# A change to a kernel

A Trainium2 kernel in raw Bass. Each change is traced through the code before it is run; then its result is given, and at the end why.

## The inputs

From the reference program:

~~~python
D_MODEL = 1024
BATCH = 1
SEQ = 256
DEPTH = 2
DEC_BATCH = 8
DEC_SEQ = 4
PAST_LEN = 1024
PAGE_SIZE = 128
N_HEADS = 8
N_KV = 2
HEAD_DIM = 64
GROUP = N_HEADS // N_KV
CMP_LEN = 32
CMP_STRIDE = 16
SEL_BLOCK = 64
N_SEL = 16
WINDOW = 512
Q_BLOCK = 128
ROPE_THETA = 10000.0
SSM_HEADS = 8
SSM_HEAD_DIM = 64
SSM_INNER = SSM_HEADS * SSM_HEAD_DIM
SSM_GROUPS = 2
SSM_STATE = 64
SSM_CONV = 4
SSM_CONV_DIM = SSM_INNER + 2 * SSM_GROUPS * SSM_STATE
SSM_CHUNK = 128
SC_DIM = 512
SC_WIDTH = 3
N_BRANCH = 3
BRANCH_DIM = 512
D_FF = 2816
N_EXPERTS = 8
TOP_K = 2
D_FF_EXPERT = 3584
N_DENSE = (DEPTH + 1) // 2
N_MOE = DEPTH // 2
EPS = 1e-6
NEG_INF = -1e30
FORCED_SCORE = 1e4
Q_DIM = N_HEADS * HEAD_DIM
KV_DIM = N_KV * HEAD_DIM
SPLITS = (Q_DIM, 6 * KV_DIM, 3 * N_HEADS, SSM_INNER, SSM_CONV_DIM, SSM_HEADS, SC_DIM, SC_DIM, SC_DIM, N_BRANCH * D_MODEL)
IN_DIM = sum(SPLITS)
kernel_name = 'nsa_ssd_shortconv_gated_hybrid_step'
~~~

The reference program's inputs, by name, type and shape:

~~~text
x_prompt: float32 [1, 256, 1024]
x_sample: float32 [8, 4, 1024]
cache_nsa_pages: float32 [2, 80, 128, 4, 2, 64]
cache_nsa_window: float32 [2, 8, 512, 2, 2, 64]
state_ssm: float32 [2, 8, 8, 64, 64]
state_ssm_conv: float32 [2, 8, 3, 768]
state_shortconv: float32 [2, 8, 2, 512]
page_table: int32 [8, 8]
norm_mix: float32 [2, 1024]
w_in: float32 [2, 1024, 7200]
q_norm: float32 [2, 64]
k_norm: float32 [2, 3, 64]
w_cmp: float32 [2, 2, 32, 64, 64]
ssm_conv_w: float32 [2, 4, 768]
ssm_conv_b: float32 [2, 768]
ssm_dt_bias: float32 [2, 8]
ssm_a_log: float32 [2, 8]
ssm_d: float32 [2, 8]
ssm_norm: float32 [2, 512]
sc_conv_w: float32 [2, 3, 512]
w_branch: float32 [2, 3, 512, 1024]
w_out: float32 [2, 1024, 1024]
norm_ffn: float32 [2, 1024]
ffn_w_gate: float32 [1, 1024, 2816]
ffn_w_up: float32 [1, 1024, 2816]
ffn_w_down: float32 [1, 2816, 1024]
moe_router: float32 [1, 1024, 8]
moe_w_gate: float32 [1, 8, 1024, 3584]
moe_w_up: float32 [1, 8, 1024, 3584]
moe_w_down: float32 [1, 8, 3584, 1024]
~~~

## The kernel

This version passes the check below. Parts that the changes do not touch are left out, as marked.

~~~python
import math
from contextlib import ExitStack
import numpy as np
import concourse.bass as bass
from concourse import mybir
D, DEPTH = 1024, 2
TP, NB, TD = 256, 8, 4
TS = NB * TD
T = TP + TS
PAST, PAGE, WIN = 1024, 128, 512
NPG = PAST // PAGE
NH, NKV, HD, GRP = 8, 2, 64, 4
STRIDE, NCS, NCP = 16, 63, 15
SEL, NMID = 64, 14
SSMI, SSMN, XBC, SC = 512, 64, 768, 512
FF, FE, NE = 2816, 3584, 8
EPS, NEG = 1e-6, -1e30
P = 128
KD = D // P
HALF = NB // 2
BPS = 16
RING = 6
MARKS = 32
CAP = 96
UNROLL = 4
MAX_PASSES = -(-(NE + 2 * (TP + NB * TD) // (CAP + 1)) // UNROLL) * UNROLL
SLOTF = BPS * P
NQKV = 10
REST = ([("x", j) for j in range(6)] + [("z", j) for j in range(4)] + [(k, j) for j in range(4) for k in "ch"]
        + [("b", j) for j in range(4)])
NREST = len(REST)
EARLY = 3
UNIT_REST = [None if n in (3, 6, 9) else EARLY + n - n // 3 for n in range(12)]
CMP1_UNIT = 3
MERGE = [(br, m) for br in (0, 2, 1) for m in range(KD)]
GROUPS = [range(u, u + 2) for u in range(0, 2 * KD, 2)] + [range(u, u + 4) for u in range(2 * KD, 3 * KD, 4)]
NCMPB = 16
CPG = PAGE // STRIDE
JP = STRIDE // 2
MIX_BLOCKS = NQKV * KD + 2 * NCMPB + NREST * KD + 3 * KD * KD + 12 * KD + KD * KD
NFD, NFE = FF // P, FE // P
FFN_BLOCKS = NFD * 3 * KD
EXP_BLOCKS = NFE * 3 * KD
LAYER_SLOT = [0, (MIX_BLOCKS + FFN_BLOCKS) // BPS]
PRE_SLOTS = (2 * MIX_BLOCKS + FFN_BLOCKS) // BPS
EXP_SLOTS = EXP_BLOCKS // BPS
N_SLOTS = PRE_SLOTS + NE * EXP_SLOTS
assert (MIX_BLOCKS % BPS, FFN_BLOCKS % BPS, EXP_BLOCKS % BPS, EXP_SLOTS % RING) == (0, 0, 0, 0)
MORE = (MAX_PASSES - NE) // UNROLL
TILES = [(0, 128), (128, 128), (256, 32)]
NCHUNK = 3
QT = 32
FCH = 4 * P
GU_A = [[(0, 0), (1, 0), (2, 0), (0, 1)], [(1, 1), (2, 1), (0, 2), (1, 2)], [(2, 2), (0, 3), (1, 3), (2, 3)]]
GU_B = [[(0, 4), (1, 4), (2, 4), (0, 5)], [(1, 5), (2, 5), (0, 6), (1, 6)]]
GU_LAST = (2, 6)
F_A = 4 * FCH
F_B = FE - F_A
DN_A = [(0, 0), (1, 0), (2, 0), (0, 512)]
DN_B = [(1, 512), (1, 768), (2, 512), (2, 768)]
def constants():
    c = {}
    eye = np.eye(P, dtype=np.float32)
    i = np.arange(P)
    c["eps"] = np.full((P, 1), EPS, np.float32)
    c["zero"] = np.zeros((P, 1), np.float32)
    c["ident"] = eye
    c["ones"] = np.ones((P, P), np.float32)
    c["head_ones"] = (i[:, None] // HD == i[None, :] // HD).astype(np.float32)
    rot = np.zeros((P, P), np.float32)
    for m in range(P):
        if m % HD < HD // 2:
            rot[m + HD // 2, m] = -1.0
        else:
            rot[m - HD // 2, m] = 1.0
    c["rot"] = rot
    row_b, row_g, row_r, row_t = i // 32, i // 16 % 2, i // 4 % 4, i % 4
    grp = row_b * 8 + row_g * 4 + row_t
    c["group_sum"] = (grp[:, None] == grp[None, :]).astype(np.float32)
    half = HD // 2
    inv = np.exp(np.float32(-math.log(10000.0)) * np.arange(half, dtype=np.float32) / np.float32(half)).astype(np.float32)
    pos = np.concatenate([np.arange(TP), PAST + np.tile(np.arange(TD), NB)]).astype(np.float32)
    ang = (pos[None, :] * inv[i % half][:, None]).astype(np.float32)
    c["cos"], c["sin"] = np.cos(ang).astype(np.float32), np.sin(ang).astype(np.float32)
    c["causal0"] = np.where(i[None, :] <= i[:, None], 0, NEG).astype(np.float32)
    c["causal1"] = np.where(np.arange(TP)[None, :] <= i[:, None] + P, 0, NEG).astype(np.float32)
    end = np.arange(NCP) * STRIDE + 31
    qp = i[:, None] + P * np.arange(2)[None, :]
    vis = end[None, None, :] <= qp[:, :, None]
    c["cmp_mask"] = np.where(vis, 0, NEG).astype(np.float32).reshape(P, -1)
    c["cmp_any"] = vis.any(-1).astype(np.float32)
    tb, tt = np.arange(TS) // TD, np.arange(TS) % TD
    new = [np.where((tb[None, :] == (row_b + HALF * h)[:, None]) & (tt[None, :] <= row_t[:, None]), 0, NEG) for h in range(2)]
    c["new_mask"] = np.concatenate(new, 1).astype(np.float32)
    c["win_mask"] = np.where(np.arange(TD)[None, :] > row_t[:, None], 0, NEG).astype(np.float32)
    c["blk_idx"] = np.broadcast_to(np.arange(1, NMID + 1, dtype=np.float32), (P, NMID))
    c["upto0"] = (i[:, None] <= i[None, :]).astype(np.float32)
    c["decay_mask0"] = ((1 - c["upto0"]) * NEG).astype(np.float32)
    same = tb[:, None] == tb[None, :]
    up = np.zeros((P, TS), np.float32)
    up[:TS] = same & (tt[:, None] <= tt[None, :])
    c["upto2"] = up
    c["decay_mask2"] = ((1 - up) * NEG).astype(np.float32)
    sb = np.zeros((P, TS), np.float32)
    sb[:TS] = same
    c["same2"] = sb
    bc = np.zeros((P, NB), np.float32)
    bc[:TS] = tb[:, None] == np.arange(NB)[None, :]
    c["in_batch"] = bc
    c["iota"] = np.broadcast_to(np.arange(4 * CAP, dtype=np.float32), (P, 4 * CAP))
    c["before"] = (i[:, None] < i[None, :]).astype(np.float32)
    c["exp_rank"] = np.broadcast_to(NE - np.arange(NE, dtype=np.float32), (P, NE))
    sel = np.zeros((P, 12, P), np.float32)
    for br in range(3):
        for r in range(GRP):
            for g in range(NKV):
                sel[(g * GRP + r) * 3 + br, br * GRP + r, g * HD:(g + 1) * HD] = 1
    c["gate_sel"] = sel.reshape(P, -1)
    return c
CONST = constants()
# ... lines 121 to 124 left out
N_CONST = _n
FIRST_CONST = CONST_AT["ones"][0] + CONST_AT["ones"][1]
PAR = {"norm_mix": KD, "norm_ffn": KD, "qk_norm": 7, "conv_w": 4 * 6, "conv_b": 6, "ssm_d": 4, "ssm_norm": 4,
# ... lines 128 to 130 left out
    PAR_AT[_k] = (_n, _v)
    _n += _v
N_PAR = _n
XBCW = 3 + TP + NB * (3 + TD)
SCW = 2 + TP + NB * (2 + TD)
def build(nc, xT_in, consts, params, wstream, page_table, cmp_pages, slc_pages, win_kT, win_v, win_rows,
          ssm_in, conv_in, sc_in, y_out, kv_out, win_out, ssm_p_out, ssm_s_out, conv_out, sc_out):
    f32, i32 = mybir.dt.float32, mybir.dt.int32
    ALU, ACT, AX = mybir.AluOpType, mybir.ActivationFunctionType, mybir.AxisListType
    V, A = nc.vector, nc.scalar
    with ExitStack() as ctx:
        def sb(name, cols, dt=f32):
            return ctx.enter_context(nc.sbuf_tensor(name, [P, cols], dt))
        def sem(name):
            return ctx.enter_context(nc.semaphore(name))
        xT_ = sb("xT", KD * T)
        xn_ = sb("xn", KD * T)
# ... lines 148 to 155 left out
        std = sb("std", T)
        mark = sb("mark", 2 * MARKS)
        REG = 12100
        reg = sb("phase_region", REG)
        ptab = sb("ptab", NB * NPG, i32)
        passes = sb("passes", 3 * 16, i32)
        def view(t, off, *dims):
            n = int(np.prod(dims))
            ap = t[:, off:off + n]
            if len(dims) == 2:
                ap = ap.rearrange("p (a b) -> p a b", b=dims[1])
            elif len(dims) == 3:
                ap = ap.rearrange("p (a b c) -> p a b c", b=dims[1], c=dims[2])
            elif len(dims) == 4:
                ap = ap.rearrange("p (a b c d) -> p a b c d", b=dims[1], c=dims[2], d=dims[3])
            return ap
# ... lines 172 to 174 left out
            def __init__(self, at):
                self.at = at
            def __call__(self, *dims):
                ap = view(reg, self.at, *dims)
                self.at += int(np.prod(dims))
                assert self.at <= REG, self.at
                return ap
# ... lines 182 to 245 left out
        def gate_buffer(u):
            return early_gates[:, u, :] if u < 4 else tmp[:, 4 + u % 4, :]
        rf = Region(0)
        h = rf(NFD, T)
        gs_ = rf(2, T)
        rm = Region(0)
        xtok = rm(3, D)
        he = rm(NFE, CAP)
        xe = rm(KD, CAP)
        pick, pickw = rm(3, CAP), rm(3, CAP)
        spread = rm(T)
        yS = rm(D)
        sg = rm(3, FCH)
        hq = [view(tmp_, r * FCH, FCH) for r in range(4)] + [view(oN_, 0, FCH), view(oN_, FCH, P)]
# ... lines 260 to 264 left out
        def C(name, rows=P):
            a, n = CONST_AT[name]
            return cst[0:rows, a:a + n]
        def PR(l, name, i=0, n=1):
            a, _ = PAR_AT[name]
            a += l * N_PAR + i
            return par[:, a:a + n]
        def bc(ap, axis, n):
            a = ap.unsqueeze(axis)
            shape = list(a.shape)
            shape[axis] = n
            return a.to_broadcast(shape)
        psum = [ctx.enter_context(nc.psum_tensor(f"bank{i}", [P, 512], f32)) for i in range(8)]
# ... lines 278 to 282 left out
        names = ("const_in tables_in x_in ptab_in sq_ready xn_ready x_ready small_ready gates_ready qkv_ready qksq_ready "
                 "qk_normed qk_ready vtok_ready vcT_ready vc_ready smax exp_ready pt_ready otok_ready "
                 "qbd_ready scmax sc_exp pc_ready ptc_ready ssmax ss_exp pts_ready orow_ready gT_ready attn_done "
                 "st_in xbcc_raw xbcc_ready cols_ready spa sp_exp ea_ready dD_ready eb_ready seg_ready dec_exp "
                 "dec_ready tl_sub tl_ready cp_ready xdt_ready btok_ready h_ready bm_ready y_ready ysq_ready "
                 "oS_ready part_sum merged_ready cnt_ready pick_ready table_ready zero_ready "
                 "re_sub re_exp kv_done hp_done hs_done cc_done win_done dve_chain act_chain zeroed y_done "
                 "oC_ready hs_in kxk_ready kxv_ready").split()
        S = {n: sem(n) for n in names}
        use_of = {}
        moe_base = [0]
        MOE_USES = 32
        assert MOE_USES % 8 == 0
        def filled(key, it=None):
            u = use_of[key]
            n = u // 8 + 1
            return bank_full[u % 8], n if it is None else it * (MOE_USES // 8) + n
        def released(key, it=None, back=0):
            u = use_of[key]
            n = u // 8 + 1 - back * (MOE_USES // 8)
            return bank_free[u % 8], n if it is None else it * (MOE_USES // 8) + n
        def bank_of(key):
            return psum[use_of[key] % 8]
        def free(key):
            return bank_free[use_of[key] % 8]
        FILLS = [(l, hf, what) for l in range(DEPTH) for hf, what in (
# ... lines 309 to 315 left out
        def page_slot(f):
            return 4096 * fill_at[f][0]
        UNITS = [(g, qt, br) for g in range(NKV) for qt in range(2) for br in range(3)]
        block = ctx.enter_context(nc.Block())
        @block.tensor
        def _(pe):
# ... lines 322 to 324 left out
            def bank(key):
                u = uses[0]
                uses[0] += 1
                use_of[key] = u
                if u >= 8:
                    pe.wait_ge(bank_free[u % 8], u // 8)
                return psum[u % 8], bank_full[u % 8]
            def wblock():
                n = blk[0]
                blk[0] += 1
                s, o = divmod(n, BPS)
                release = None
                if s != last_slot[0]:
                    pe.wait_ge(w_full[s % RING], 16 * (s // RING + 1))
                    if s > 0:
                        release = w_free[(s - 1) % RING]
                    last_slot[0] = s
                a = (s % RING) * SLOTF + o * P
                return wring[:, a:a + P], release
            def product(key, n, rhs, width=T, w=wblock):
                ps, done = bank(key)
                for k in range(n):
                    wb, release = w()
                    mm = nc.tensor.matmul(ps[:, 0:width], wb, rhs(k), start=(k == 0), stop=(k == n - 1))
                    if release is not None:
                        mm.then_inc(release, 1)
                mm.then_inc(done, 1)
            def column_sum(key, n, lhs, rhs):
                ps, done = bank(key)
                for k in range(n):
                    mm = nc.tensor.matmul(ps[:, 0:T], lhs, rhs(k), start=(k == 0), stop=(k == n - 1))
                mm.then_inc(done, 1)
            def rms_sum(l, which):
                ps, done = bank(("ss", l, which))
                for k in range(KD):
                    pe.wait_ge(S["sq_ready"], KD * (2 * l + which) + k + 1)
                    mm = nc.tensor.matmul(ps[:, 0:T], C("ones"), tmp[:, k, :], start=(k == 0), stop=(k == KD - 1))
                mm.then_inc(done, 1)
            def normed_tile(k):
                pe.wait_ge(S["xn_ready"], KD + k + 1)
                return xn[:, k, :]
# ... lines 366 to 391 left out
                nc.tensor.transpose(ps[0:24, 0:TS], gates[0:TS, 2, :], C("ident", TS)[:, 0:TS]).then_inc(done, 1)
# ... lines 393 to 398 left out
                def rest(i):
                    product(("rest", l, i), KD, lambda k: xn[:, k, :])
# ... lines 401 to 473 left out
                def unit_transposes(n):
                    g, qt, br = UNITS[n]
                    w = NCP if br == 0 else P
                    nkc = 1 if br == 0 else qt + 1
                    s = S_p[n % 2][:, 0:GRP * w * nkc].rearrange("p (r k) -> p r k", r=GRP)
                    pe.wait_ge(S["exp_ready"], 12 * l + n + 1)
                    for kc in range(nkc):
                        ps, done = bank(("T", l, n, kc))
                        for r in range(GRP):
                            mm = nc.tensor.transpose(ps[0:w, r * P:(r + 1) * P], s[:, r, kc * w:(kc + 1) * w], ident)
                        mm.then_inc(done, 1)
                def unit_out(n):
                    g, qt, br = UNITS[n]
                    w = NCP if br == 0 else P
                    nkc = 1 if br == 0 else qt + 1
                    pe.wait_ge(S["pt_ready"], 12 * l + n + 1)
                    ps, done = bank(("O", l, n))
                    for r in range(GRP):
                        for kc in range(nkc):
                            v = vcp[0:w, g * HD:(g + 1) * HD] if br == 0 else vtok[:, kc, br, g * HD:(g + 1) * HD]
                            mm = nc.tensor.matmul(ps[:, r * HD:(r + 1) * HD], PT_p[0:w, kc, r * P:(r + 1) * P], v,
                                                  start=(kc == 0), stop=(kc == nkc - 1))
                    mm.then_inc(done, 1)
# ... lines 497 to 593 left out
                def merge_gates(q):
                    for u in GROUPS[q]:
                        product(("gate", l, u), KD, lambda k: xn[:, k, :])
                def merge_group(q):
                    merge_gates(q)
                    for u in GROUPS[q]:
                        product(("proj", l, u), 4, lambda k: o_br[MERGE[u][0]][:, k, :])
# ... lines 601 to 639 left out
                    def y_of(g, h2, j):
                        return y[g][0][HD * h2:HD * h2 + HD, j * n:(j + 1) * n]
# ... lines 642 to 723 left out
                mm = nc.tensor.matmul(o, C("before", n)[:, 0:n], mask[0:n, tt, :], start=(tt == 0), stop=True)
            mm.then_inc(done, 1)
            at = [0]
            inloop = [None]
            def pbank(key):
                u = base + at[0]
                at[0] += 1
                use_of[key] = u
                pe.wait_ge(bank_free[u % 8], inloop[0] * (MOE_USES // 8) + u // 8)
                return psum[u % 8], bank_full[u % 8]
            def gather(bank_, key):
                for hf in range(2):
                    ps, done = bank_((key, hf))
                    for k in range(4):
                        for tt in range(3):
                            c0 = (4 * hf + k) * P
                            mm = nc.tensor.matmul(ps[:, k * CAP:(k + 1) * CAP], xtok[:, tt, c0:c0 + P], pick[:, tt, :],
                                                  start=(tt == 0), stop=(tt == 2))
                    mm.then_inc(done, 1)
            def scatter(key):
                for m in range(KD):
                    ps, done = pbank((key, m))
                    nc.tensor.matmul(ps[:, 0:T], yS[0:CAP, m * P:(m + 1) * P], spread[0:CAP, :], start=True, stop=True)\
                        .then_inc(done, 1)
            pe.wait_ge(S["pick_ready"], 1)
            pe.wait_ge(*released(("xtk", 2, 1)))
            gather(bank, "xe0")
            pe.wait_ge(S["table_ready"], 1)
            n_it = pe.value_load(passes[0:1, 33:34], min_val=NE // UNROLL, max_val=MAX_PASSES // UNROLL)
            pe.wait_ge(*released(("xe0", 1)))
            base = uses[0]
            assert blk[0] == PRE_SLOTS * BPS
            with pe.Fori(0, n_it) as it:
                for i in [it * UNROLL + n for n in range(UNROLL)]:
# ... lines 758 to 760 left out
                    def wcols(col, n):
                        s, o = divmod(col, SLOTF)
                        assert o + n <= SLOTF and s in (slot[0], slot[0] + 1)
                        release = None
                        if s != slot[0]:
                            slot[0] = s
                            pe.wait_ge(w_full[(PRE_SLOTS + s) % RING],
                                       i * (16 * EXP_SLOTS // RING) + 16 * ((PRE_SLOTS + s) // RING + 1))
                            release = w_free[(PRE_SLOTS + s - 1) % RING]
                        a = ((PRE_SLOTS + s) % RING) * SLOTF + o
                        return wring[:, a:a + n], release
                    def quad(ps, q, n, lhsT, col, start, stop):
                        w, release = wcols(col, n)
                        mm = nc.tensor.matmul(ps[QT * q:QT * q + QT, 0:n], lhsT, w, start=start, stop=stop)
                        if release is not None:
                            mm.then_inc(release, 1)
                        return mm
                    def gate_up(rounds, first, at_col, chunk0, width, last):
                        banks = {}
                        for k in range(KD):
                            for part in range(2):
                                c0 = at_col + (2 * k + part) * width
                                for r, units in enumerate(rounds):
                                    key = ("gu", first + r, part)
                                    if k == 0:
                                        banks[key] = pbank(key)
                                    ps, done = banks[key]
                                    for q, (t, c) in enumerate(units):
                                        mm = quad(ps, q, FCH, xe[:, k, QT * t:QT * t + QT], c0 + (c - chunk0) * FCH,
                                                  k == 0, k == KD - 1)
                                    if k == KD - 1:
                                        mm.then_inc(done, 1)
                                if last is not None:
                                    t, c = last
                                    key = ("gu", first + len(rounds), part)
                                    if k == 0:
                                        banks[key] = pbank(key)
                                    ps, done = banks[key]
                                    for q in range(4):
                                        mm = quad(ps, q, P, xe[:, k, QT * t:QT * t + QT], c0 + (c - chunk0) * FCH + q * P,
                                                  k == 0, k == KD - 1)
                                    if k == KD - 1:
                                        mm.then_inc(done, 1)
                    def to_features(r, cols):
                        ps, done = pbank(("ht", r))
                        pe.wait_ge(*released(("gu", r, 1), i))
                        for j in range(cols // P):
                            mm = nc.tensor.transpose(ps[:, j * P:(j + 1) * P], hq[r][:, j * P:(j + 1) * P], ident)
                        mm.then_inc(done, 1)
                    use_of[("dn", 0)] = base + MOE_USES - 2
                    use_of[("dn", 1)] = base + MOE_USES - 1
                    use_of[("xe", 1)] = base + MOE_USES - 3
                    pe.wait_ge(*released(("xe", 1), i, 1))
                    gate_up(GU_A, 0, 0, 0, F_A, None)
                    pe.wait_ge(*released(("dn", 0), i, 1))
                    pe.wait_ge(*released(("dn", 1), i, 1))
                    scatter("sc")
                    ps, done = pbank(("sp", 0))
                    for tt in range(2):
                        mm = nc.tensor.transpose(ps[0:CAP, tt * P:(tt + 1) * P], pickw[:, tt, :], ident)
                    mm.then_inc(done, 1)
                    ps, done = pbank(("sp", 1))
                    nc.tensor.transpose(ps[0:CAP, 0:P], pickw[:, 2, :], ident).then_inc(done, 1)
                    gate_up(GU_B, 3, 2 * KD * F_A, 4, F_B, GU_LAST)
                    for r in range(6):
                        to_features(r, FCH if r < 5 else P)
                    pe.wait_ge(S["pick_ready"], i + 2)
                    gather(pbank, "xe")
                    pe.wait_ge(*released(("ht", 5), i))
                    psA, doneA = pbank(("dn", 0))
                    psB, doneB = pbank(("dn", 1))
                    for k in range(NFE):
                        c0 = 2 * KD * FE + k * D
                        for q, (t, n0) in enumerate(DN_A):
                            mm = quad(psA, q, 512, he[:, k, QT * t:QT * t + QT], c0 + n0, k == 0, k == NFE - 1)
                        if k == NFE - 1:
                            mm.then_inc(doneA, 1)
                        for q, (t, n0) in enumerate(DN_B):
                            mm = quad(psB, q, 256, he[:, k, QT * t:QT * t + QT], c0 + n0, k == 0, k == NFE - 1)
                        if k == NFE - 1:
                            mm.then_inc(doneB, 1)
                    assert at[0] == MOE_USES and slot[0] == EXP_SLOTS - 1
                    assert (use_of[("dn", 0)], use_of[("dn", 1)], use_of[("xe", 1)]) == (base + 30, base + 31, base + 29)
            inloop[0] = n_it * UNROLL - 1
            pe.wait_ge(*released(("dn", 0), n_it * UNROLL - 1))
            pe.wait_ge(*released(("dn", 1), n_it * UNROLL - 1))
            scatter("sc_last")
        @block.sync
        def _(sp):
            sp.dma_start(xT_[:, :], xT_in).then_inc(S["x_in"], 16)
            sp.dma_start(cst[:, 0:FIRST_CONST], consts[:, 0:FIRST_CONST]).then_inc(S["const_in"], 16)
            sp.dma_start(par[:, :], params).then_inc(S["const_in"], 16)
            def load(pos, index):
                sp.dma_start(wring[:, pos * SLOTF:(pos + 1) * SLOTF],
                             wstream[index, :, :].rearrange("a p n -> (a p) n")).then_inc(w_full[pos], 16)
            for s in range(RING):
                load(s, bass.ds(s, 1))
                if s == 1:
                    sp.dma_start(cst[:, FIRST_CONST:], consts[:, FIRST_CONST:]).then_inc(S["tables_in"], 16)
            known = PRE_SLOTS + RING
            def weights(a, b):
                rounds = (b - a) // RING
                if rounds > 1:
                    with sp.Fori(0, rounds) as i:
                        for j in range(RING):
                            pos = (a + j) % RING
                            sp.wait_ge(w_free[pos], i + (a + j) // RING)
                            load(pos, bass.ds(i * RING + (a + j), 1))
                    a += rounds * RING
                for s in range(a, b):
                    sp.wait_ge(w_free[s % RING], s // RING)
                    load(s % RING, bass.ds(s, 1))
            weights(RING, known)
            sp.wait_ge(S["table_ready"], 1)
            n_pass = sp.value_load(passes[0:1, 32:33], min_val=NE, max_val=MAX_PASSES)
            def pass_slots(i, ex, first, last):
                for s in range(first, last):
                    pos = (PRE_SLOTS + s) % RING
                    sp.wait_ge(w_free[pos], i * (EXP_SLOTS // RING) + (PRE_SLOTS + s) // RING)
                    load(pos, bass.ds(ex * EXP_SLOTS + (PRE_SLOTS + s), 1))
            with sp.Fori(0, n_pass - 1) as i:
                ex = sp.value_load(passes[0:1, bass.ds(i, 1)], min_val=0, max_val=NE - 1)
                pass_slots(i, ex, RING, EXP_SLOTS)
                ex2 = sp.value_load(passes[0:1, bass.ds(i + 1, 1)], min_val=0, max_val=NE - 1)
                pass_slots(i + 1, ex2, 0, RING)
            ex = sp.value_load(passes[0:1, bass.ds(n_pass - 1, 1)], min_val=0, max_val=NE - 1)
            pass_slots(n_pass - 1, ex, RING, EXP_SLOTS)
            sp.wait_ge(S["x_ready"], 1)
            sp.dma_start(y_out, xT_[:, :]).then_inc(S["y_done"], 16)
            sp.wait_ge(S["y_done"], 16)
        @block.gpsimd
        def _(pool):
            pool.dma_start(ptab[0:1, :], page_table).then_inc(S["ptab_in"], 16)
            pool.wait_ge(S["ptab_in"], 16)
            n_pool = cmp_pages.shape[0] // DEPTH
            def fill(f):
                l, hf, what = f
                idx = FILLS.index(f)
                pos = idx % 3
                at = page_slot(f)
                if idx >= 3:
                    pl, phf, pw = FILLS[idx - 3]
                    last = {"cmp0": ("cmp", pl, phf, 1, 0), "cmp1": ("cmp", pl, phf, 1, 1),
                            "slc0": ("Os", pl, phf, 1), "slc1": ("Os", pl, phf, 1), "win": ("Os", pl, phf, 2)}[pw]
                    pool.wait_ge(*filled(last))
                if what == "win":
                    pool.dma_start(view(pages, at, HALF, WIN),
                                 win_kT[l, :, hf * HALF:(hf + 1) * HALF, :]).then_inc(pg_full[pos], 16)
                    for bi in range(HALF):
                        pool.dma_start(view(pages, at + 2048 + bi * 512, 4, P),
                                     win_v[l, hf * HALF + bi]).then_inc(pg_full[pos], 16)
                    return
                first = (hf * HALF + 2 * int(what[3])) * NPG
                with pool.Fori(0, 2 * NPG) as i:
                    page = pool.value_load(ptab[0:1, bass.ds(i + first, 1)], min_val=0, max_val=n_pool - 1)
                    if what[:3] == "cmp":
                        pool.dma_start(pages[:, bass.ds(i * 2 * P + at, 2 * P)],
                                       cmp_pages[bass.ds(page + l * n_pool, 1), :, :].rearrange("a p n -> (a p) n")).then_inc(pg_full[pos], 16)
                    else:
                        pool.dma_start(pages[:, bass.ds(i * 2 * P + at, 2 * P)],
                                       slc_pages[bass.ds(page + l * n_pool, 1), :, :].rearrange("a p n -> (a p) n")).then_inc(pg_full[pos], 16)
            pool.wait_ge(w_full[2], 16)
            for f in FILLS[0:3]:
                fill(f)
            for l in range(DEPTH):
                pool.dma_start(sc_st, sc_in[l]).then_inc(S["st_in"], 16)
                pool.dma_start(cv_st, conv_in[l]).then_inc(S["st_in"], 16)
                pool.dma_start(win_out[l], win_rows[l, :, TD:, :]).then_inc(S["win_done"], 16)
                pool.wait_ge(S["qk_ready"], l + 1)
                pool.dma_start(kv_out[l], qkv[:, 4:10, :]).then_inc(S["kv_done"], 16)
                for f in FILLS[3:10] if l == 0 else FILLS[13:20]:
                    fill(f)
                pool.wait_ge(S["cols_ready"], l + 1)
                pool.dma_start(conv_out[l], conv_keep).then_inc(S["cc_done"], 16)
                pool.dma_start(sc_out[l], sc_keep).then_inc(S["cc_done"], 16)
                pool.wait_ge(S["oC_ready"], l + 1)
                pool.wait_ge(*released(("proj", l, 3)))
                pool.dma_start(hs, ssm_in[l]).then_inc(S["hs_in"], 16)
                if l == 0:
                    for f in FILLS[10:13]:
                        fill(f)
                pool.wait_ge(S["h_ready"], 2 * l + 2)
                pool.dma_start(ssm_p_out[l], hT).then_inc(S["hp_done"], 16)
                pool.wait_ge(S["y_ready"], l + 1)
                pool.dma_start(ssm_s_out[l], hs).then_inc(S["hs_done"], 16)
                pool.wait_ge(S["hp_done"], 16 * (l + 1))
                pool.wait_ge(S["hs_done"], 16 * (l + 1))
            pool.wait_ge(S["win_done"], 32)
        @block.scalar
        def _(act):
            chain, marks = [0], [0]
            def link(ins):
                chain[0] += 1
                ins.then_inc(S["act_chain"], 1)
                act.wait_ge(S["act_chain"], chain[0])
            def copy(out, in_):
                return A.activation(out, in_, ACT.Copy)
            def evac(key, out, cols, rows=P, name=None):
                act.wait_ge(*filled(key))
                ps = bank_of(key)
                src = ps[0:rows, 0:cols]
                if len(out.shape) == 3:
                    src = src.rearrange("p (a b) -> p a b", b=out.shape[2])
                copy(out, src).then_inc(free(key), 1)
            def evac_cmp(key, out):
                act.wait_ge(*filled(key))
                ps = bank_of(key)
                copy(out, ps[:, 0:2 * (NCS + 2)].rearrange("p (b c) -> p b c", b=2)[:, :, 1:NCS + 1]).then_inc(free(key), 1)
            def signal(name):
                marks[0] += 1
                k = marks[0] % MARKS
                A.activation(mark[0:1, k:k + 1], eps[0:1, :], ACT.Copy).then_inc(S[name], 1)
# ... lines 973 to 976 left out
            def rms(l, which):
                for k in range(KD):
                    if which:
                        act.wait_ge(*released(("o", l, k)))
                    elif l:
                        act.wait_ge(*released(("fd", k)))
                    A.activation(tmp[:, k, :], xT[:, k, :], ACT.Square).then_inc(S["sq_ready"], 1)
                act.wait_ge(*filled(("ss", l, which)))
                ps = bank_of(("ss", l, which))
                A.activation(std[:, :], ps[:, 0:T], ACT.Sqrt, bias=eps, scale=1.0 / D).then_inc(free(("ss", l, which)), 1)
            for l in range(DEPTH):
# ... lines 988 to 1010 left out
                for p2 in range(2):
                    for g in range(NKV):
                        last = copy(kx[HD * p2:HD * p2 + HD, 1, :, g, :],
                                    qkv[HD * g:HD * g + HD, 7, 0:TP].rearrange("p (c j q) -> p q j c", q=2, j=JP)[:, p2])
                last.then_inc(S["kxv_ready"], 1)
                act.wait_ge(*filled(("gT", l)))
                ps = bank_of(("gT", l))
# ... lines 1018 to 1072 left out
                for hf in range(2):
# ... lines 1074 to 1077 left out
                    signal("vc_ready")
                    act.wait_ge(S["scmax"], it + 1)
                    A.activation(S_c[:, 0:NCS], S_c[:, 0:NCS], ACT.Exp, bias=smx[:, 0:1], accum_out=ssm[:, 0:1]).then_inc(S["sc_exp"], 1)
                    rest(12 + 5 * hf)
                    evac(("Tc", l, hf), PT_c[0:NCS, :], P, NCS)
                    signal("ptc_ready")
                    for o, br, ncol in ((1, 2, WIN), (2, 1, PAST)):
                        act.wait_ge(S["ssmax"], 2 * it + o)
                        A.activation(S_s[:, 0:ncol + TS], S_s[:, 0:ncol + TS], ACT.Exp, bias=smx[:, br:br + 1],
                                     accum_out=ssm[:, br:br + 1]).then_inc(S["ss_exp"], 1)
# ... lines 1088 to 1098 left out
                def sigmoid(q):
                    for u in GROUPS[q]:
                        key = ("gate", l, u)
                        act.wait_ge(*filled(key))
                        v = u - 4
                        if 4 <= v < KD:
                            act.wait_ge(*released(("proj", l, v)))
                        elif v >= KD:
                            act.wait_ge(S["part_sum"], 2 * KD * l + v - KD + 1)
                        A.activation(gate_buffer(u), bank_of(key)[:, 0:T], ACT.Sigmoid).then_inc(free(key), 1)
# ... lines 1109 to 1144 left out
                        A.activation(gs_[:, f % 2, :], ps[:, 0:T], ACT.Silu).then_inc(free(("fg", f)), 1)
            act.wait_ge(S["re_sub"], 1)
            A.activation(re, re, ACT.Exp).then_inc(S["re_exp"], 1)
            for tt, (t0, n) in enumerate(TILES):
                for hf in range(2):
                    evac(("xtk", tt, hf), xtok[0:n, tt, 512 * hf:512 * hf + 512], 512, n)
            def take(key, out, rows, cols, it):
                act.wait_ge(*filled(key, it))
                ps = bank_of(key)
                src = ps[0:rows, 0:cols]
                if len(out.shape) == 3:
                    src = src.rearrange("p (a b) -> p a b", b=out.shape[2])
                copy(out, src).then_inc(free(key), 1)
            def take_gather(key, it):
                for hf in range(2):
                    take((key, hf), xe[:, 4 * hf:4 * hf + 4, :], P, 4 * CAP, it)
            act.wait_ge(S["zero_ready"], 1)
            take_gather("xe0", None)
            act.wait_ge(S["table_ready"], 1)
            n_it = act.value_load(passes[0:1, 33:34], min_val=NE // UNROLL, max_val=MAX_PASSES // UNROLL)
            with act.Fori(0, n_it) as it:
                for i in [it * UNROLL + n for n in range(UNROLL)]:
                    def silu(r, cols):
                        key = ("gu", r, 0)
                        if r >= 3:
                            act.wait_ge(*released(("gu", r - 3, 1), i))
                        else:
                            act.wait_ge(*released(("gu", r + 3, 1), i, 1))
                        act.wait_ge(*filled(key, i))
                        A.activation(sg[:, r % 3, 0:cols], bank_of(key)[:, 0:cols], ACT.Silu).then_inc(free(key), 1)
                    def features(r, units):
                        act.wait_ge(*filled(("ht", r), i))
                        v = bank_of(("ht", r))[:, 0:FCH].rearrange("p (j s) -> p j s", j=4)
                        q = 0
                        while q < 4:
                            t, c = units[q]
                            n = len([u for u in units if u[1] == c])
                            last = copy(he[:, 4 * c:4 * c + 4, QT * t:QT * (t + n)], v[:, :, QT * q:QT * (q + n)])
                            q += n
                        last.then_inc(free(("ht", r)), 1)
                    for r in range(3):
                        silu(r, FCH)
                    take(("sp", 0), spread[0:CAP, 0:2 * P], CAP, 2 * P, i)
                    take(("sp", 1), spread[0:CAP, 2 * P:T], CAP, TS, i)
                    for r in range(3, 6):
                        silu(r, FCH if r < 5 else P)
                    for r, units in enumerate(GU_A + GU_B):
                        features(r, units)
                    take(("ht", 5), he[:, 4 * GU_LAST[1]:4 * GU_LAST[1] + 4, QT * GU_LAST[0]:QT * GU_LAST[0] + QT], P, 4 * QT, i)
                    take_gather("xe", i)
                    act.wait_ge(*filled(("dn", 0), i))
                    ps = bank_of(("dn", 0))
                    copy(yS[0:CAP, 0:512], ps[0:CAP, 0:512])
                    copy(yS[0:QT, 512:D], ps[CAP:P, 0:512]).then_inc(free(("dn", 0)), 1)
        @block.vector
        def _(dve):
            chain, marks = [0], [0]
            def link(ins):
                chain[0] += 1
                ins.then_inc(S["dve_chain"], 1)
                dve.wait_ge(S["dve_chain"], chain[0])
            def signal(name):
                marks[0] += 1
                k = MARKS + marks[0] % MARKS
                V.memset(mark[0:1, k:k + 1], 0.0).then_inc(S[name], 1)
# ... lines 1210 to 1214 left out
            def rms(l, which, w):
                dve.wait_ge(*released(("ss", l, which)))
                link(V.reciprocal(std[:, :], std[:, :]))
                for k in range(KD):
                    V.scalar_tensor_tensor(xn[:, k, :], xT[:, k, :], PR(l, w, k), std[:, :], ALU.mult, ALU.mult)\
                        .then_inc(S["xn_ready"], 1)
                dve.wait_ge(S["xn_ready"], KD * (2 * l + which + 1))
            for l in range(DEPTH):
# ... lines 1223 to 1238 left out
                for p2 in range(2):
                    for g in range(NKV):
                        last = V.tensor_copy(kx[HD * p2:HD * p2 + HD, 0, :, g, :],
                                             qkv[HD * g:HD * g + HD, 4, 0:TP].rearrange("p (c j q) -> p q j c", q=2, j=JP)[:, p2])
                last.then_inc(S["kxk_ready"], 1)
                def unit_softmax(n):
                    g, qt, br = UNITS[n]
# ... lines 1246 to 1452 left out
                V.tensor_tensor(oC, oC, sconv, ALU.mult).then_inc(S["oC_ready"], 1)
# ... lines 1454 to 1586 left out
            def best(src, sel, m):
                link(V.tensor_reduce(m, src, AX.X, ALU.max))
                link(V.tensor_tensor(sel, src, m.to_broadcast([P, 3, NE]), ALU.is_equal))
                link(V.tensor_tensor(sel, sel, prefer, ALU.mult))
                link(V.tensor_reduce(rg1, sel, AX.X, ALU.max))
                link(V.tensor_tensor(sel, prefer, rg1.to_broadcast([P, 3, NE]), ALU.is_equal))
# ... lines 1593 to 1632 left out
            link(V.tensor_scalar(tabf[:, 32:33], tabf[:, 33:34], float(UNROLL), None, ALU.mult))
            V.tensor_copy(passes[0:1, :], tabf[0:1, :]).then_inc(S["table_ready"], 1)
            dve.wait_ge(S["table_ready"], 1)
            def make_pick(i):
                ex = dve.value_load(passes[0:1, bass.ds(i, 1)], min_val=0, max_val=NE - 1)
                slot = dve.value_load(passes[0:1, bass.ds(i + 16, 1)], min_val=0, max_val=3 * CAP)
                for tt, (t0, n) in enumerate(TILES):
                    mine = rank[0:n, tt, bass.ds(ex, 1)]
                    slots = C("iota", n)[:, bass.ds(slot, CAP)]
                    V.tensor_scalar(pickw[0:n, tt, :], slots, mine, rt[0:n, tt, bass.ds(ex, 1)], ALU.is_equal, ALU.mult)
                    last = V.tensor_scalar(pick[0:n, tt, :], slots, mine, None, ALU.is_equal)
                last.then_inc(S["pick_ready"], 1)
            V.memset(yS, 0.0)
            V.memset(pick, 0.0)
            link(V.memset(pickw, 0.0))
            V.memset(spread, 0.0).then_inc(S["zero_ready"], 1)
            make_pick(0)
            n_it = dve.value_load(passes[0:1, 33:34], min_val=NE // UNROLL, max_val=MAX_PASSES // UNROLL)
            def add_scatter(key, it):
                for m in range(KD):
                    dve.wait_ge(*filled((key, m), it))
                    ps = bank_of((key, m))
                    last = V.tensor_tensor(xT[:, m, :], xT[:, m, :], ps[:, 0:T], ALU.add)
                    last.then_inc(free((key, m)), 1)
            with dve.Fori(0, n_it) as it:
                for i in [it * UNROLL + n for n in range(UNROLL)]:
                    def up(r, cols):
                        dve.wait_ge(*released(("gu", r, 0), i))
                        dve.wait_ge(*filled(("gu", r, 1), i))
                        ps = bank_of(("gu", r, 1))
                        V.tensor_tensor(hq[r], sg[:, r % 3, 0:cols], ps[:, 0:cols], ALU.mult).then_inc(free(("gu", r, 1)), 1)
                    for r in range(3):
                        up(r, FCH)
                    add_scatter("sc", i)
                    dve.wait_ge(*filled(("sp", 1), i))
                    make_pick(i + 1)
                    for r in range(3, 6):
                        up(r, FCH if r < 5 else P)
                    dve.wait_ge(*filled(("dn", 1), i))
                    ps = bank_of(("dn", 1))
                    for q, (t, n0) in enumerate(DN_B):
                        last = V.tensor_copy(yS[QT * t:QT * t + QT, n0:n0 + 256], ps[QT * q:QT * q + QT, 0:256])
                    last.then_inc(free(("dn", 1)), 1)
            add_scatter("sc_last", n_it * UNROLL - 1)
            signal("x_ready")
def blocks(w):
    K, N = w.shape
    return w.reshape(K // P, P, N // P, P).transpose(2, 0, 1, 3)
def head_tiles(cols):
    return cols.reshape(NKV, GRP, HD).transpose(1, 0, 2).reshape(-1)
# ... lines 1683 to 1685 left out
    def put(b):
        nonlocal at
        b = b.reshape(-1, P, P)
        out[at:at + len(b)] = b
        at += len(b)
# ... lines 1691 to 1724 left out
def feature_cols(v, n):
    return v.reshape(-1, P).T.reshape(P, -1)
def layer_params(a):
    out = np.zeros((P, DEPTH, N_PAR), np.float32)
    def put(l, name, v):
        at, n = PAR_AT[name]
        out[:, l, at:at + n] = v.reshape(P, n)
    for l in range(DEPTH):
        put(l, "norm_mix", feature_cols(a["norm_mix"][l], KD))
        put(l, "norm_ffn", feature_cols(a["norm_ffn"][l], KD))
        qk = np.concatenate([np.tile(a["q_norm"][l], (4, 2)), np.tile(a["k_norm"][l], (1, 2))])
# ... lines 1736 to 1741 left out
        put(l, "dt_bias", np.tile(a["ssm_dt_bias"][l], (P, 1)))
        put(l, "a_log", np.tile(a["ssm_a_log"][l], (P, 1)))
# ... lines 1744 to 1749 left out
def kernel(**inputs):
# ... lines 1751 to 1754 left out
    arrays, args = {}, []
    def ext(name, arr):
        arr = np.ascontiguousarray(arr)
        arrays["in_" + name] = arr
        args.append(nc.dram_tensor("in_" + name, arr.shape, mybir.dt.from_np(arr.dtype), kind="ExternalInput").ap())
    def out(name, shape):
        args.append(nc.dram_tensor("out_" + name, shape, mybir.dt.float32, kind="ExternalOutput").ap())
# ... lines 1762 to 1782 left out
    out("kv", (DEPTH, P, 6, T))
    out("win_keep", (DEPTH, NB, WIN - TD, 2 * P))
    out("ssm_p", (DEPTH, P, GRP, HD))
    out("ssm_s", (DEPTH, P, NB, GRP, HD))
    out("conv_last", (DEPTH, P, 6, 3 + NB * 3))
    out("sc_last", (DEPTH, P, 4, 2 + NB * 2))
    build(nc, *args)
    res = run_bass_kernel_spmd(nc, [arrays], core_ids=[0]).results[0]
    r = {k[4:]: res[k] for k in res if k.startswith("out_")}
    y = r["y"].reshape(P, KD, T).transpose(2, 1, 0).reshape(T, D)
    kv = r["kv"].reshape(DEPTH, NKV, HD, 2, 3, T).transpose(0, 5, 4, 3, 1, 2)
    rows = kv[:, :, 0:2].reshape(DEPTH, T, 4, NKV, HD)
    wkv = kv[:, :, 2]
# ... lines 1796 to 1808 left out
    return tuple(np.ascontiguousarray(v) for v in (
        y[:TP].reshape(1, TP, D), y[TP:].reshape(NB, TD, D), nsa_p, nsa_s, win_p, win_s, ssm_p, ssm_s,
        conv_p, conv_s, sc_p, sc_s))
~~~

## The check

Each version is built for the chip and then run in the instruction-level simulator with its race detector on. The run must end, and the outputs must be finite and agree with the reference within bounds. A version can fail by a data race, a semaphore race, a deadlock, NaN or inf, wrong values, a read of memory that it has not written, or a refusal by the build. The simulator fills memory that was never written with NaN and refuses most reads of bytes that still belong to an earlier tile.

## Change 1, to the kernel above

~~~diff
--- before.py
+++ after.py
@@ -56,6 +56,7 @@
 GU_LAST = (2, 6)
 F_A = 4 * FCH
 F_B = FE - F_A
+TURN_AT = 20
 DN_A = [(0, 0), (1, 0), (2, 0), (0, 512)]
 DN_B = [(1, 512), (1, 768), (2, 512), (2, 768)]
 def constants():
@@ -108,6 +109,7 @@
     bc[:TS] = tb[:, None] == np.arange(NB)[None, :]
     c["in_batch"] = bc
     c["iota"] = np.broadcast_to(np.arange(4 * CAP, dtype=np.float32), (P, 4 * CAP))
+    c["tok_id"] = (i[:, None] + P * np.arange(3)[None, :]).astype(np.float32)
     c["before"] = (i[:, None] < i[None, :]).astype(np.float32)
     c["exp_rank"] = np.broadcast_to(NE - np.arange(NE, dtype=np.float32), (P, NE))
     sel = np.zeros((P, 12, P), np.float32)
@@ -134,7 +136,7 @@
 XBCW = 3 + TP + NB * (3 + TD)
 SCW = 2 + TP + NB * (2 + TD)
 def build(nc, xT_in, consts, params, wstream, page_table, cmp_pages, slc_pages, win_kT, win_v, win_rows,
-          ssm_in, conv_in, sc_in, y_out, kv_out, win_out, ssm_p_out, ssm_s_out, conv_out, sc_out):
+          ssm_in, conv_in, sc_in, y_out, kv_out, win_out, ssm_p_out, ssm_s_out, conv_out, sc_out, tok_rows):
     f32, i32 = mybir.dt.float32, mybir.dt.int32
     ALU, ACT, AX = mybir.AluOpType, mybir.ActivationFunctionType, mybir.AxisListType
     V, A = nc.vector, nc.scalar
@@ -159,6 +161,8 @@
         reg = sb("phase_region", REG)
         ptab = sb("ptab", NB * NPG, i32)
         passes = sb("passes", 3 * 16, i32)
+        slot_tok = sb("slot_tok", 1, i32)
+        turn = sb("turn", 1)
         def view(t, off, *dims):
             n = int(np.prod(dims))
             ap = t[:, off:off + n]
@@ -250,6 +254,7 @@
         gs_ = rf(2, T)
         rm = Region(0)
         xtok = rm(3, D)
+        xrow = view(xn_, 0, D)
         he = rm(NFE, CAP)
         xe = rm(KD, CAP)
         pick, pickw = rm(3, CAP), rm(3, CAP)
@@ -287,7 +292,7 @@
                  "dec_ready tl_sub tl_ready cp_ready xdt_ready btok_ready h_ready bm_ready y_ready ysq_ready "
                  "oS_ready part_sum merged_ready cnt_ready pick_ready table_ready zero_ready "
                  "re_sub re_exp kv_done hp_done hs_done cc_done win_done dve_chain act_chain zeroed y_done "
-                 "oC_ready hs_in kxk_ready kxv_ready").split()
+                 "oC_ready hs_in kxk_ready kxv_ready xtok_ready rows_out idx_ready xrow_in turn_ready").split()
         S = {n: sem(n) for n in names}
         use_of = {}
         moe_base = [0]
@@ -740,6 +745,18 @@
                             mm = nc.tensor.matmul(ps[:, k * CAP:(k + 1) * CAP], xtok[:, tt, c0:c0 + P], pick[:, tt, :],
                                                   start=(tt == 0), stop=(tt == 2))
                     mm.then_inc(done, 1)
+            def slot_tokens():
+                ps, done = pbank(("idx",))
+                for tt, (t0, n) in enumerate(TILES):
+                    mm = nc.tensor.matmul(ps[0:CAP, 0:1], pick[0:n, tt, :], C("tok_id", n)[:, tt:tt + 1], start=(tt == 0), stop=(tt == 2))
+                mm.then_inc(done, 1)
+            def turn_rows():
+                for hf in range(2):
+                    ps, done = pbank(("xe", hf))
+                    for k in range(4):
+                        c0 = (4 * hf + k) * P
+                        mm = nc.tensor.transpose(ps[:, k * CAP:(k + 1) * CAP], xrow[0:CAP, c0:c0 + P], C("ident", CAP)[:, 0:CAP])
+                    mm.then_inc(done, 1)
             def scatter(key):
                 for m in range(KD):
                     ps, done = pbank((key, m))
@@ -807,29 +824,30 @@
                         for j in range(cols // P):
                             mm = nc.tensor.transpose(ps[:, j * P:(j + 1) * P], hq[r][:, j * P:(j + 1) * P], ident)
                         mm.then_inc(done, 1)
-                    use_of[("dn", 0)] = base + MOE_USES - 2
-                    use_of[("dn", 1)] = base + MOE_USES - 1
-                    use_of[("xe", 1)] = base + MOE_USES - 3
+                    use_of[("dn", 0)] = base + MOE_USES - 4
+                    use_of[("dn", 1)] = base + MOE_USES - 3
+                    use_of[("xe", 1)] = base + MOE_USES - 1
                     pe.wait_ge(*released(("xe", 1), i, 1))
                     gate_up(GU_A, 0, 0, 0, F_A, None)
                     pe.wait_ge(*released(("dn", 0), i, 1))
                     pe.wait_ge(*released(("dn", 1), i, 1))
                     scatter("sc")
-                    ps, done = pbank(("sp", 0))
-                    for tt in range(2):
+                    ps, done = pbank(("sp",))
+                    for tt in range(3):
                         mm = nc.tensor.transpose(ps[0:CAP, tt * P:(tt + 1) * P], pickw[:, tt, :], ident)
                     mm.then_inc(done, 1)
-                    ps, done = pbank(("sp", 1))
-                    nc.tensor.transpose(ps[0:CAP, 0:P], pickw[:, 2, :], ident).then_inc(done, 1)
                     gate_up(GU_B, 3, 2 * KD * F_A, 4, F_B, GU_LAST)
                     for r in range(6):
                         to_features(r, FCH if r < 5 else P)
                     pe.wait_ge(S["pick_ready"], i + 2)
-                    gather(pbank, "xe")
+                    slot_tokens()
                     pe.wait_ge(*released(("ht", 5), i))
                     psA, doneA = pbank(("dn", 0))
                     psB, doneB = pbank(("dn", 1))
                     for k in range(NFE):
+                        if k == TURN_AT:
+                            pe.wait_ge(S["xrow_in"], i * 16 + 16)
+                            turn_rows()
                         c0 = 2 * KD * FE + k * D
                         for q, (t, n0) in enumerate(DN_A):
                             mm = quad(psA, q, 512, he[:, k, QT * t:QT * t + QT], c0 + n0, k == 0, k == NFE - 1)
@@ -840,7 +858,7 @@
                         if k == NFE - 1:
                             mm.then_inc(doneB, 1)
                     assert at[0] == MOE_USES and slot[0] == EXP_SLOTS - 1
-                    assert (use_of[("dn", 0)], use_of[("dn", 1)], use_of[("xe", 1)]) == (base + 30, base + 31, base + 29)
+                    assert (use_of[("dn", 0)], use_of[("dn", 1)], use_of[("xe", 1)]) == (base + 28, base + 29, base + 31)
             inloop[0] = n_it * UNROLL - 1
             pe.wait_ge(*released(("dn", 0), n_it * UNROLL - 1))
             pe.wait_ge(*released(("dn", 1), n_it * UNROLL - 1))
@@ -946,6 +964,20 @@
                 pool.wait_ge(S["hp_done"], 16 * (l + 1))
                 pool.wait_ge(S["hs_done"], 16 * (l + 1))
             pool.wait_ge(S["win_done"], 32)
+            nc.gpsimd.memset(turn[:, :], 0.0).then_inc(S["turn_ready"], 1)
+            pool.wait_ge(S["turn_ready"], 1)
+            pool.wait_ge(S["xtok_ready"], 1)
+            for tt, (t0, n) in enumerate(TILES):
+                pool.dma_start(tok_rows[t0:t0 + n, :], xtok[0:n, tt, :]).then_inc(S["rows_out"], 16)
+            pool.wait_ge(S["rows_out"], 48)
+            pool.wait_ge(S["table_ready"], 1)
+            n_it = pool.value_load(passes[0:1, 33:34], min_val=NE // UNROLL, max_val=MAX_PASSES // UNROLL)
+            with pool.Fori(0, n_it) as it:
+                for i in [it * UNROLL + n for n in range(UNROLL)]:
+                    pool.wait_ge(*released(("idx",), i))
+                    nc.gpsimd.tensor_tensor(turn[0:1, :], turn[0:1, :], turn[0:1, :], ALU.add)
+                    pool.indirect_dma_start(xrow[0:CAP, :], None, tok_rows, bass.IndirectOffsetOnAxis(ap=slot_tok[0:CAP, 0:1], axis=0))\
+                        .then_inc(S["xrow_in"], 16)
         @block.scalar
         def _(act):
             chain, marks = [0], [0]
@@ -1148,6 +1180,7 @@
             for tt, (t0, n) in enumerate(TILES):
                 for hf in range(2):
                     evac(("xtk", tt, hf), xtok[0:n, tt, 512 * hf:512 * hf + 512], 512, n)
+            signal("xtok_ready")
             def take(key, out, rows, cols, it):
                 act.wait_ge(*filled(key, it))
                 ps = bank_of(key)
@@ -1184,8 +1217,7 @@
                         last.then_inc(free(("ht", r)), 1)
                     for r in range(3):
                         silu(r, FCH)
-                    take(("sp", 0), spread[0:CAP, 0:2 * P], CAP, 2 * P, i)
-                    take(("sp", 1), spread[0:CAP, 2 * P:T], CAP, TS, i)
+                    take(("sp",), spread[0:CAP, 0:T], CAP, T, i)
                     for r in range(3, 6):
                         silu(r, FCH if r < 5 else P)
                     for r, units in enumerate(GU_A + GU_B):
@@ -1664,10 +1696,12 @@
                     for r in range(3):
                         up(r, FCH)
                     add_scatter("sc", i)
-                    dve.wait_ge(*filled(("sp", 1), i))
+                    dve.wait_ge(*filled(("sp",), i))
                     make_pick(i + 1)
                     for r in range(3, 6):
                         up(r, FCH if r < 5 else P)
+                    dve.wait_ge(*filled(("idx",), i))
+                    V.tensor_copy(slot_tok[0:CAP, :], bank_of(("idx",))[0:CAP, 0:1]).then_inc(free(("idx",)), 1)
                     dve.wait_ge(*filled(("dn", 1), i))
                     ps = bank_of(("dn", 1))
                     for q, (t, n0) in enumerate(DN_B):
@@ -1786,6 +1820,7 @@
     out("ssm_s", (DEPTH, P, NB, GRP, HD))
     out("conv_last", (DEPTH, P, 6, 3 + NB * 3))
     out("sc_last", (DEPTH, P, 4, 2 + NB * 2))
+    args.append(nc.dram_tensor("tok_rows", (T, D), mybir.dt.float32, kind="Internal").ap())
     build(nc, *args)
     res = run_bass_kernel_spmd(nc, [arrays], core_ids=[0]).results[0]
     r = {k[4:]: res[k] for k in res if k.startswith("out_")}
~~~

### Trace

1. The hunks in order.
- `TURN_AT = 20` names a down-projection step.
- Constant `tok_id` adds 3 columns to `cst`.
- `build` takes the DRAM tensor `tok_rows`.
- SBUF gains `slot_tok` (1 int32 column) and `turn` (1 fp32 column).
- `xrow` is a view of `xn_` columns 0..1023.
- Five semaphores are added.
- PE gains `slot_tokens` (bank "idx") and `turn_rows` (banks "xe" 0 and 1). "sp" shrinks to one bank, and the dn/xe positions move.
- Pool gains the `turn` memset, three row stores, and a loop of `tensor_tensor` plus indirect DMA.
- ACT signals `xtok_ready` and takes "sp" once. DVE waits on the new "sp" and copies the ids to `slot_tok`.
- The host appends `tok_rows` as Internal.

2. Bank count per pass. gate_up A takes 0..5, scatter 6..13, sp 14, gate_up B 15..20 and ht 21..26. Then come idx 27, dn 28 and 29, and xe 30 and 31. The total is 32 = `MOE_USES`. The presets `MOE_USES - 4`, `- 3`, `- 1` give 28, 29, 31, which agrees with the final assert.

3. Do the back-waits of pass 0 still protect `xe`, `yS` and `spread`? `released(("xe", 1), i, 1)` now points at use base-1, which is ("xe0",1). ACT frees that after `act.wait_ge(S["zero_ready"], 1)`, and that signal follows the memsets of `yS`, `pick`, `pickw` and `spread`. The dn back-waits point at base-4 and base-3. Pass-0 uses base+4 and base+5 wait on those same frees anyway. The explicit `released(("xe0", 1))` wait also stands, so scatter 0 reads zeros.

4. Can the new bank order deadlock?
- Next-pass uses 0..5 need previous 24..29: ht3, ht4, ht5, idx, dn0, dn1. ACT frees the ht banks and dn0, DVE frees idx and dn1, and none of them needs the next pass.
- sp 14 needs use 6, freed by `add_scatter`.
- ht 21..26 need 13..18, and idx 27 needs 19. dn needs 20 and 21, and xe needs 22 and 23; all are freed by then.
- DVE reaches idx after `up(5)`. PE reaches it after `pick_ready >= i + 2`, which `make_pick(i + 1)` gave before `up(3)`.
- ACT waits for xe after the features, and PE fills xe at k = 20, before dn ends at k = 27. ACT holds nothing needed by k 20..27.
- The Pool chain is idx filled, DVE copy, Pool wait, DMA, `xrow_in`. No wait in it depends on PE going beyond k = 20. No cycle exists.

5. "sp" contents. Three transposes write `ps[0:CAP, tt * P:(tt + 1) * P]`, 384 columns in all, under 512. `take` copies 288; columns 256..287 are tokens of tile 2. `pickw` rows above 31 in tile 2 come from the memset. DVE waits for `filled(("sp",), i)`, raised on the last transpose, before overwriting `pickw`.

6. Is `pick` overwritten under a reader? `slot_tokens` of pass i reads what `make_pick(i + 1)` wrote. Pass i+1 rewrites it only after DVE passed `filled(("idx",), i)`. In pass 0, `gather(bank, "xe0")` precedes the sp transposes on PE, and the Trainium skill's TensorE page says matmuls complete in program order.

7. Token ids. Each assigned slot has one matching token, otherwise the old gather would have summed rows. `tok_id[p, tt]` = p + 128*tt, so ids run 0..287. The output is [96,1], contracted over 128, 128 and 32 rows. An empty slot gives 0, hence row 0: a finite row where zeros stood before. Its row in `spread` is zero because `pickw` is zero there, so the scatter adds nothing. The fp32 to int32 copy is of exact integers.

8. Is `tok_id` loaded before use? It sits in the same constant tail as `iota` and `before`. PE already uses `before` earlier; the `tables_in` wait on PE lies in a left-out part. One DMA brings both.

9. `tok_rows`. ACT's `signal("xtok_ready")` follows all six evacuations on a FIFO engine. Pool waits for it, stores rows 0:128, 128:256 and 256:288, and waits for 48, the full total. All 288 rows exist before the first indirect read, so every id is in bounds.

10. `slot_tok` reuse. DVE writes it and increments idx's free. Pool waits `i * 4 + n` on that and issues the DMA. DVE rewrites it in pass i+1 only after PE filled idx again, and PE had waited `xrow_in >= i*16 + 16` in pass i. Values by pass are 16, 32, ..., 16*n_pass, with one DMA in flight, so the counts cannot mix.

11. `xrow` over `xn_`. The printed late readers of `xn` are on PE, ahead of idx in order. idx filled, DVE and Pool then order the DMA write after them. The next DMA write follows `turn_rows` through the next idx fill. Rows 0:96 are written in full and only those are read, through a 96×96 identity into 128 × 96 outputs, 384 columns. Whether a left-out view shares `xn_` is unseen.

12. `xe` overwrite. ACT takes xe after PE fills it at k = 20, and PE finished reading the old `xe` in gate_up B. The next gate_up waits on the new release. The two transpose banks differ from both dn banks, so the open accumulations keep their bits.

13. `turn` on Pool. Memset increments `turn_ready` and Pool waits. Then each pass runs `nc.gpsimd.tensor_tensor(turn[0:1, :], ...)` with no increment, reading what the previous pass wrote. Is that pair ordered? The Trainium skill's GPSIMD page warns only where a different core wrote the partitions; each core finishes its share of N before N+1. Partition 0 belongs to core 0 in both, and a whole pass with its semaphore chain lies between. That chain runs through the indirect DMA, whose descriptors come from Pool after the add, but its completion is not the add's own completion. A strict detector could count this as an unordered read after write, as the DVE code's use of `link` suggests for that engine. On the machine the pair is safe; this is the weakest place. The value stays 0 and nobody consumes it.

14. Legality. GpSimd touches only SBUF, and the indirect DMA goes out on the Pool queue, where it is allowed. DVE reads one PSUM operand and writes int32 to SBUF. `tok_rows` is last in both the signature and `args`. SBUF growth is 20 bytes before padding.

15. Weighing. Banks, counts, ids and buffer lifetimes close. The riskiest new access is the DMA write into `xrow`, closed by `pool.wait_ge(*released(("idx",), i))` one way and `pe.wait_ge(S["xrow_in"], i * 16 + 16)` the other. The remaining doubt is the unsignalled `turn` update, where a failure would be a data race. The forecast is a pass, with that doubt kept.

Verdict before the run: it passes the check (chance of passing: 62 in 100).

### Result

The version failed with a data race.

~~~text
RaceCondition: Single-core race (core 0)
READ(turn) without proper synchronization with prior op WRITE(turn) which is Pool instruction #305, but this READ is only synchronized with Pool instructions through #300.
Prior Instruction I-9393 :  PL TensorTensor wait:S[bank_free1]>=R[Pool_tmp_9390] out=[dt.float32@turn_set:[[1, 1], [1, 1]]] in=[dt.float32@turn_set:[[1, 1], [1, 1]], dt.float32@turn_set:[[1, 1], [1, 1]]] op=AluOpType.add 
Current Instruction I-9404 :  PL TensorTensor wait:S[bank_free1]>=R[Pool_tmp_9401] out=[dt.float32@turn_set:[[1, 1], [1, 1]]] in=[dt.float32@turn_set:[[1, 1], [1, 1]], dt.float32@turn_set:[[1, 1], [1, 1]]] op=AluOpType.add 
~~~

## Trying a fix

Step 13 found it: I-9393, Pool instruction #305, writes `turn`, and I-9404 is the next unrolled pass's add reading it, synchronized only through #300. Each add must signal completion and the next must wait for it. The `bank_free1` waits supply neither.

~~~diff
--- before.py
+++ after.py
@@ -975,6 +975,7 @@
             with pool.Fori(0, n_it) as it:
                 for i in [it * UNROLL + n for n in range(UNROLL)]:
+                    pool.wait_ge(S["turn_ready"], i + 1)
                     pool.wait_ge(*released(("idx",), i))
-                    nc.gpsimd.tensor_tensor(turn[0:1, :], turn[0:1, :], turn[0:1, :], ALU.add)
+                    nc.gpsimd.tensor_tensor(turn[0:1, :], turn[0:1, :], turn[0:1, :], ALU.add).then_inc(S["turn_ready"], 1)
                     pool.indirect_dma_start(xrow[0:CAP, :], None, tok_rows, bass.IndirectOffsetOnAxis(ap=slot_tok[0:CAP, 0:1], axis=0))\
                         .then_inc(S["xrow_in"], 16)
~~~

The memset brings `turn_ready` to 1 and each add raises it by one, so waiting for `i + 1` covers the memset and all earlier adds. Each increment follows its own pass's wait, so no count is ambiguous, and the last needs no waiter. The idx wait still sits directly before the add. The remaining risk is a second fault in the indirect DMA, `slot_tok`, or an unseen sharer of `xn_`, which this early race could have hidden. Chance of passing: 82 in 100.

The patched version passed the check.

The run confirms that `turn_ready`, incremented by each add and awaited at `i + 1`, closes the reported race and that no second fault stood behind it; the patched version was not run on a chip. The patch cures the fault with a real completion wait and keeps every part of the change. No other printed place shows the same slip.

## Why change 1 failed

A Pool read of bytes that an earlier Pool instruction wrote needs a wait on a semaphore that proves that write complete, or an explicit drain between them; the message reports this pair as having no proper synchronization. Before the change there was no `turn` and so no such pair.

On a chip only the checker objects. Both operands start at partition 0 and cover one partition, so one core does both, while the skill's warning concerns different cores. Every value is 0 and nothing consumes `turn` (not run).

The trace in hindsight. Step 13 reached the exact pair and then wrote: "On the machine the pair is safe; this is the weakest place." It even noted that the chain through the indirect DMA gives no completion of the add. The forecast leaned on safety on one Q7 core, although a version fails the check by a data race even where a chip would give the right values.

The printed code pointed the other way. The change itself follows the memset with `then_inc(S["turn_ready"], 1)` and a wait on the same engine before the first add, and DVE's `link` does the same for its dependent pairs.

Step 15 then ranked the `xrow` DMA as the riskiest access, though steps 10 and 11 had closed it with completion waits on both sides. It left `turn` as a doubt despite finding no ordering line. The bank positions, the thresholds and the 20 bytes of growth recount correctly.

To carry over. When a change adds a Pool instruction in a loop that reads its own earlier output, look for a semaphore whose increment proves that write complete and which is waited on before the next trip's read, or for an explicit drain before that read. A chain through a DMA issued after it, or the use of a single core, does not satisfy the race detector.
